# A change to a kernel

A Trainium2 kernel in raw Bass. Each change is traced through the code before it is run; then its result is given, and at the end why.

## The inputs

From the reference program:

~~~python
D_MODEL = 1024
BATCH = 1
SEQ = 256
DEPTH = 2
N_MIXERS = 2
N_A = (DEPTH + 1) // 2
N_B = DEPTH // 2
LRU_WIDTH = D_MODEL
N_LRU_BLOCKS = 4
LRU_BLOCK = LRU_WIDTH // N_LRU_BLOCKS
CONV_WIDTH = 4
LRU_C = 8.0
A_MIN = 0.9
A_MAX = 0.999
HEAD_DIM = 64
N_HEADS = D_MODEL // HEAD_DIM
Q_BLOCK = 128
D_FF = int(math.ceil(8 * D_MODEL / 3 / 256)) * 256
RMS_EPS = 1e-6
DEPTH_2 = 1
MOBA_HEADS = 8
MOBA_HEAD_DIM = 64
MOBA_WIDTH = MOBA_HEADS * MOBA_HEAD_DIM
MOBA_BLOCK = 256
MOBA_TOPK = 3
MOBA_QCHUNK = 128
HGRN_HEADS = 4
HGRN_KDIM = 128
HGRN_VDIM = 128
HGRN_WIDTH = HGRN_HEADS * HGRN_VDIM
HGRN_CHUNK = 64
LOG_DECAY_MASK = -1e4
EXP_CLIP = 30.0
REL_BUCKETS = 32
REL_MAX_DIST = 2048
PLE_DIM = 256
NEG_INF = -1e30
IN_COLS = (MOBA_WIDTH,) * 4 + (HGRN_HEADS * HGRN_KDIM,) * 2 + (HGRN_WIDTH,) * 2 + (D_MODEL,) * 2
IN_WIDTH = sum(IN_COLS)
_drawn_inputs = setup_inputs
def setup_inputs(seed=0):
    out = dict(first_inputs(seed))
    for name, value in second_inputs(seed + 1).items():
        if name != "x":
            out[name + "_2"] = value
    return out
def setup_inputs(seed=0):
    import zlib
    import numpy as np
    out = dict(_drawn_inputs(seed))
    spreads = {}
    factors = {'lru_gate_b': 8.0,
     'q_norm_gain_2': 8.0,
     'k_norm_gain_2': 8.0,
     'hgrn_out_gain_2': 4.085,
     'rel_bias_2': 5.824}
    for name, (base, spread) in spreads.items():
        noise = np.random.default_rng([zlib.crc32(name.encode()), seed]).standard_normal(out[name].shape)
        drawn = base * np.exp(spread * noise) if base else spread * noise
        out[name] = jnp.asarray(drawn.astype(out[name].dtype))
    for name, factor in factors.items():
        out[name] = (out[name] * factor).astype(out[name].dtype)
    return out
~~~

## The kernel

This version passes the check below. Parts that the changes do not touch are left out, as marked.

~~~python
import math
from contextlib import ExitStack
import concourse.bass as bass
from concourse import mybir
F32 = mybir.dt.float32
F32R = mybir.dt.float32r
U32 = mybir.dt.uint32
ALU = mybir.AluOpType
ACT = mybir.ActivationFunctionType
P = 128
S = 256
D = 1024
DT = D // P
FF = 2816
PAIR = 2 * S
# ... lines 16 to 58 left out
for _name, _n in (("ident", 128), ("mean_d", 128), ("anti", 128), ("suffix", 128), ("neg", 128),
# ... lines 60 to 76 left out
XT_BANKS = {key: n + 1 for n, key in enumerate(
# ... lines 78 to 96 left out
def build(nc, t, out):
    ctx = ExitStack()
    with ctx:
        def sb(name, shape, dt=F32):
            return ctx.enter_context(nc.sbuf_tensor(name, shape, dt))
        def sem(name):
# ... lines 103 to 119 left out
        def over(name, kb, shape, dt=F32):
            return nc.alloc_sbuf_tensor_at("a_" + name, shape, dt, offset=base + int(kb * 1024))
# ... lines 122 to 142 left out
        x_blocks = [over(f"x_blocks{n}", kb, [P, 4, 4, 2, 32]) for n, kb in enumerate((44, 12))]
        x_part = [over(f"x_part{n}", kb, [P, 4, S]) for n, kb in enumerate((48, 16))]
# ... lines 145 to 149 left out
        zz = [over(f"zz{n}", kb, [P, 4, 384]) for n, kb in enumerate((12, 52))]
        ee = over("ee", 18, [P, 4, 384])
        pos = over("pos", 24, [P, 4, 384])
        ww = over("ww", 30, [P, 4, 384])
        fail_sum = over("fail_sum", 58, [P, 2, 384])
        wt = over("w_t", 61, [P, 4, 384])
        past = over("past", 67, [P, 384])
        ohi = over("ohi", 36, [P, 4, PAIR], F32R)
        olo = over("olo", 44, [P, 4, PAIR], F32R)
        fb = over("fb", 0, [P, 2, PAIR])
        score = over("score", 0, [P, HGRN_HEADS * 2, P])
        qb = over("qb", 4, [P, 2, PAIR])
        kb = over("kb", 8, [P, 2, PAIR])
        cum = over("cum", 12, [P, 1024])
        vb = over("vb", 16, [P, 2, 512])
        cross = over("cross", 20, [P, HGRN_HEADS, P])
        mq = over("mq", 22, [P, 4, S])
        mk = over("mk", 26, [P, 4, S])
        mv = over("mv", 30, [P, 2, 512])
        e_odd = over("e_odd", 30, [P, 1024])
        e_even = over("e_even", 34, [P, 1024])
        qe = over("qe", 38, [P, 1024])
        ke = over("ke", 42, [P, 1024])
# ... lines 173 to 178 stand in the diff
        ones = over("ones", 74, [P, S])
        bg = over("bg", 50, [P, 2, PAIR])
        turned_x = [over(f"turned_x{n}", kb, [P, DT, P], F32R) for n, kb in enumerate((46, 50))]
        square_hi = [over(f"square_hi{n}", kb, [P, 1024], F32R) for n, kb in enumerate((12, 0))]
        square_lo = [over(f"square_lo{n}", kb, [P, 1024], F32R) for n, kb in enumerate((42, 4))]
        mean_r = over("mean_r", 75, [P, P], F32R)
        mean_vr = over("mean_vr", 75.5, [P, P], F32R)
        out_sq_hi = over("out_sq_hi", 12, [P, 1024], F32R)
        out_sq_lo = over("out_sq_lo", 30, [P, 1024], F32R)
        ga = over("ga", 22, [P, 4, PAIR])
        bias = over("bias", 54, [P, 8, S])
        gb = over("gb", 54, [P, 4, PAIR])
        ya = over("ya", 62, [P, 2, PAIR])
        yahi = over("yahi", 66, [P, 4, S], F32R)
        yalo = over("yalo", 70, [P, 4, S], F32R)
        ybhi = over("ybhi", 4, [P, 4, S], F32R)
        yblo = over("yblo", 8, [P, 4, S], F32R)
        mhi = over("mhi", 12, [P, DT, S], F32R)
        mlo = over("mlo", 34, [P, DT, S], F32R)
        ple = over("ple", 42, [P, 2, D])
        bank = [ctx.enter_context(nc.psum_tensor(f"bank{n}", [P, PAIR], F32)) for n in range(8)]
        bias_dram = nc.dram_tensor("bias_scratch", (8, 384), F32, kind="Internal").ap()
# ... lines 201 to 203 left out
        ident = cst("ident")
# ... lines 205 to 215 left out
        s_x = [sem(f"x_in{n}") for n in range(2)]
        s_ident, s_gain, s_par, s_const, s_p, s_relb = map(
            sem, ("ident_in", "gain_in", "par_in", "const_in", "p_in", "relb_in"))
        raw_full = [[sem(f"raw_full{n}_{half}") for half in range(2)] for n in range(RAWS)]
        hi_done, lo_dve = map(sem, ("hi_done", "lo_dve"))
        chunk_done = sem("chunk_done")
        banks_read = sem("banks_read")
        gain_t, gain_done, par_t, par_done, bkt_done, bkt_out, bias_in, p_t, p_hi, p_lo = map(
            sem, ("gain_t", "gain_done", "par_t", "par_done", "bkt_done", "bkt_out", "bias_in", "p_t", "p_hi",
                  "p_lo"))
        xt_mm, x_hi, x_lo, sq_ready, ms_ready, sd_ready, rt_ready, tok_ready, mean_ready, rs_ready, h2_ready = map(
            sem, ("xt_mm", "x_hi", "x_lo", "sq_ready", "ms_ready", "sd_ready", "rt_ready", "tok_ready",
                  "mean_ready", "rs_ready", "h2_ready"))
        bout_in, fgain_in, hg_ready = map(sem, ("bout_in", "fgain_in", "hg_ready"))
        sp_abs, tap_ready, rc_hi, rc_lo, sq_dve = map(
            sem, ("sp_abs", "tap_ready", "rc_hi", "rc_lo", "sq_dve"))
        first_t, first_hi, first_lo = map(sem, ("first_t", "first_hi", "first_lo"))
        w_first = [sem(f"w_first{n}") for n in range(4)]
        bias_rows = sem("bias_rows")
        bias_added = sem("bias_added")
        warm_ready = sem("warm_ready")
        sd_first, rt_first, x_scaled = map(sem, ("sd_first", "rt_first", "x_scaled"))
        s_turned, x_turned = map(sem, ("turned_masks_in", "x_turned"))
        lru_const, gate_mm, gate_read, a_ready, mult_ready, y_ready, y_hi, y_lo = map(
            sem, ("lru_const", "gate_mm", "gate_read", "a_ready", "mult_ready", "y_ready", "y_hi", "y_lo"))
        xt_blocks, xt_pool, xt_act = map(sem, ("xt_blocks", "xt_pool", "xt_act"))
        sig_ready, gt_blocks, gt_turned, gt_moved, g_hi, g_lo, acc_mm, acc_read = map(
            sem, ("sig_ready", "gt_blocks", "gt_turned", "gt_moved", "g_hi", "g_lo", "acc_mm", "acc_read"))
        z_mm, z_read, l_ready, pos_ready, past_t, past_ready, wt_mm, wt_read, arg_ready, w_ready, pv_mm, o_hi, o_lo = map(
            sem, ("z_mm", "z_read", "l_ready", "pos_ready", "past_t", "past_ready", "wt_mm", "wt_read", "arg_ready",
# ... lines 246 to 253 stand in the diff
            sem, ("f_in", "f_ready", "k_sig", "lv_sub", "lv_exp", "lv_ready", "lv_mm", "lv_read", "lv_zero"))
        yo_mm, yo_sq, yo_sq_lo, yo_mean, yo_sd, yo_read, yb_ready, yb_hi, yb_lo = map(
            sem, ("yo_mm", "yo_sq", "yo_sq_lo", "yo_mean", "yo_sd", "yo_read", "yb_ready", "yb_hi", "yb_lo"))
        mt_mm, m_ready, m_hi, m_lo, pg_mm, pg_sig, fin_ready, y_out = map(
            sem, ("mt_mm", "m_ready", "m_hi", "m_lo", "pg_mm", "pg_sig", "fin_ready", "y_out"))
        dve_own, act_own = sem("dve_own"), sem("act_own")
        w_in = t["lru_w_in"][0].rearrange("(k p) (c n) -> c p k n", p=P, n=S)
        w_gate = [t["lru_gate_w"][0][:, 2 * n:2 * n + 2].rearrange("g n (k p) d -> p g (n k) d", p=P)
                  for n in range(2)]
        w_lru_out = t["lru_w_out"][0].rearrange("(r k p) (c n) -> c r p k n", p=P, k=4, n=WIDE)
        w_ffn_in = t["ffn_w_in"].rearrange("l (r k p) (u q n) -> l q r u p k n", p=P, k=4, u=2, n=S)
        w_ffn_out = t["ffn_w_out"].rearrange("l (k p) (c n) -> l c p k n", p=P, n=WIDE)
        w_qkv = t["attn_w_qkv"][0].rearrange("(k p) (q c n) -> q c p k n", p=P, q=3, n=S)
        w_o = t["attn_w_o"][0].rearrange("(r k p) (c n) -> c r p k n", p=P, k=4, n=WIDE)
        w_mix_wide = t["w_in_2"][0].rearrange("(r k p) (c n) -> c r p k n", p=P, k=4, n=WIDE)
        w_mix = t["w_in_2"][0].rearrange("(k p) (c n) -> c p k n", p=P, n=S)
        w_up = {n: t[n][0].rearrange("(k p) (c n) -> c p k n", p=P, n=512)
                for n in ("w_up_a_2", "w_up_b_2")}
        w_out2 = t["w_out_2"][0].rearrange("(r k p) (c n) -> c r p k n", p=P, k=4, n=WIDE)
        w_ple = t["w_ple_2"][0].rearrange("(k p) n -> p k n", p=P)
        w_pg = t["w_ple_gate_2"][0].rearrange("(r k p) (c n) -> c r p k n", p=P, k=4, n=WIDE)
        block = ctx.enter_context(nc.Block())
# ... lines 276 to 383 left out
        def _(pe):
# ... lines 385 to 457 left out
            def values_wide(c, b, half, turned=False):
                if turned and half == 0:
                    pe.wait_ge(x_turned, 2)
# ... lines 461 to 471 left out
            def transposes(xn, j, count=None):
                for a in range(2):
                    if count is not None:
                        pe.wait_ge(banks_read, count + a + 1)
                    for m in range(2):
                        f0 = (2 * j + m) * P
                        last = nc.tensor.transpose(bank[X_BANKS[j]][:, m * S + a * P:m * S + (a + 1) * P],
                                                   h[:, a, f0:f0 + P], ident)
# ... lines 480 to 532 left out
            def first_transposes(a):
                for j in range(4):
                    for m in range(2):
# ... lines 536 to 538 left out
                        last = nc.tensor.transpose(bank[FIRST_BANKS[j][m]][:, m * S + a * P:m * S + (a + 1) * P],
                                                   scaled[:, a, f0:f0 + P], ident)
# ... lines 541 to 548 left out
            nc.tensor.transpose(bank[4][:, 0:16], prow[0:16, 0, :], ident[0:16, 0:16]).then_inc(gain_t, 1)
            first_transposes(0)
            first_transposes(1)
            def parameters():
                pe.wait_ge(s_par, 16 * 14)
                nc.tensor.transpose(bank[6][:, 0:N_A], prow[0:N_A, 0, :], ident[0:N_A, 0:N_A])
                nc.tensor.transpose(bank[6][:, N_A:N_A + N_B], prow[0:N_B, 1, :], ident[0:N_B, 0:N_B])\
                    .then_inc(par_t, 1)
            def p_transposes():
                pe.wait_ge(s_p, 16)
                pe.wait_ge(gate_read, 6)
                for m in range(2):
                    for a in range(2):
                        last = nc.tensor.transpose(bank[5][:, m * S + a * P:m * S + (a + 1) * P],
                                                   p_tok[:, a, m * P:(m + 1) * P], ident)
# ... lines 564 to 599 left out
            def ffn(layer):
                c0, _, b0 = STAGES[f"ffn_in{layer}"]
                xn = 1 + 2 * layer
                for p, (q, r) in enumerate(IN_ORDER):
# ... lines 604 to 653 left out
            def past_transposed():
                pe.wait_ge(s_const, 16)
                nc.tensor.transpose(bank[6][:, 0:P], cst("causal"), ident).then_inc(past_t, 1)
            def weight_transposes(g):
# ... lines 658 to 660 left out
                for n in range(4):
                    pe.wait_ge(w_ready, 4 * g + n + 1)
                    for d0, s0 in ((0, S), (P, 0), (S, P)):
                        last = nc.tensor.transpose(bank[4 + n][:, d0:d0 + P], ww[:, n, s0:s0 + P], ident)
# ... lines 665 to 693 left out
                columns(None, c + 2, qkv_bank(g, 2), xhi, xlo, tok=True, between=lambda g=g: logits(g),
                        after=4 if g == 1 else 2)
            o_h = ohi[:, :, :].rearrange("p a (b n) -> p (a b) n", n=S)
            o_l = olo[:, :, :].rearrange("p a (b n) -> p (a b) n", n=S)
            outputs_wide("attn_out", o_h, o_l, o_lo, 3,
                         {(0, 2): lambda: weight_transposes(GROUPS - 2), (1, 2): lambda: weighted_values(GROUPS - 2),
                          (2, 2): lambda: weight_transposes(GROUPS - 1), (3, 1): lambda: weighted_values(GROUPS - 1)})
            ffn(1)
            c0, _, b0 = STAGES["mix_in"]
            def head_squares(kind):
                pe.wait_ge(msq_lo, kind + 1)
                if kind == 0:
                    pe.wait_ge(mean_in, 1)
                if kind == 1:
                    pe.wait_ge(rs_ready, 3)
                for n in range(2):
                    cols = slice(n * PAIR, (n + 1) * PAIR)
                    nc.tensor.matmul(bank[4 + 2 * kind + n][:, :], mean_r[:, :], square_hi[kind][:, cols],
                                     start=True, stop=False)
                    last = nc.tensor.matmul(bank[4 + 2 * kind + n][:, :], mean_r[:, :], square_lo[kind][:, cols],
                                            start=False, stop=True)
                last.then_inc(mss, 1)
# ... lines 716 to 737 stand in the diff
                    hd = 4 * g + n
                    dst = bank[4][r0:r0 + 64, f * S:(f + 1) * S]
                    nc.tensor.matmul(dst, mv[:, 0, 64 * hd:64 * hd + 64], pt[:, n, 0:S],
                                     start=True, stop=False)
                    last = nc.tensor.matmul(dst[:, P:S], mv[:, 1, 64 * hd:64 * hd + 64],
                                            pt[:, n, S:384], start=False, stop=True)
                last.then_inc(mpv_mm, 1)
            def level(j):
                pe.wait_ge(lv_ready, j + 1)
                pair = 4 + 2 * (j % 2)
                if j >= 2:
                    pe.wait_ge(lv_read, j - 1)
                else:
                    pe.wait_ge(mpv_read, 2)
                m = LEVELS[j]
                q = qb[:, :, :].rearrange("p a n -> p (a n)") if j == 0 else qe
                k = kb[:, :, :].rearrange("p a n -> p (a n)") if j == 0 else ke
                for n in range(HGRN_HEADS):
                    cols = slice(n * P, (n + 1) * P)
                    if m == P:
                        last = nc.tensor.matmul(bank[pair][:, cols], k[:, n * S:n * S + P], q[:, n * S + P:(n + 1) * S],
                                                start=True, stop=True)
                    elif j == 0:
                        nc.tensor.matmul(bank[pair][:, cols], k[:, n * S:n * S + P], q[:, n * S:n * S + P],
                                         start=True, stop=True)
                        last = nc.tensor.matmul(bank[pair + 1][:, cols], turned_keys[:, n, :],
                                                q[:, n * S + P:(n + 1) * S], start=True, stop=True)
                    else:
                        late = q[:, n * S:(n + 1) * S].rearrange("p (b t) -> p b t", t=2 * m)[:, :, m:]
                        last = nc.tensor.matmul(bank[pair][:, cols], k[:, cols], late, start=True, stop=True)
                last.then_inc(lv_mm, 1)
            plan = {
                1: [lambda: factor_rows(1)],
# ... lines 771 to 780 stand in the diff
                plan[14 + j] = [lambda j=j: level(j)]
            for c in range(24):
                if c == 0:
                    first_two(c0, b0, 4)
                if c in MIX_WIDE:
                    half = MIX_WIDE[c][1]
                    values_wide(c0 + c, b0 + c - half, half, c in (10, 11))
                elif c > 1:
                    columns(None, c0 + c, b0 + c, xhi, xlo)
                for todo in plan.get(c, ()):
                    todo()
            def hgrn_outputs():
                pe.wait_ge(lv_read, len(LEVELS))
                for n in range(HGRN_HEADS):
                    dst = bank[4 + n // 2][:, n % 2 * S:(n % 2 + 1) * S]
                    v0, v1 = vb[:, 0, n * P:(n + 1) * P], vb[:, 1, n * P:(n + 1) * P]
                    nc.tensor.matmul(dst[:, 0:P], v0, score[:, 2 * n, :], start=True, stop=True)
                    nc.tensor.matmul(dst[:, P:S], v0, cross[:, n, :], start=True, stop=False)
                    last = nc.tensor.matmul(dst[:, P:S], v1, score[:, 2 * n + 1, :],
                                            start=False, stop=True)
                last.then_inc(yo_mm, 1)
            def hgrn_squares():
                pe.wait_ge(mean_in, 2)
# ... lines 804 to 820 left out
            def mixed_transposes(c):
                pe.wait_ge(m_ready, 2 * c + 2)
                for n in (2 * c, 2 * c + 1):
                    for m in range(2):
                        f0 = (2 * (n % 2) + m) * P
                        for a in range(2):
                            last = nc.tensor.transpose(bank[4 + n][:, m * S + a * P:m * S + (a + 1) * P],
                                                       ga[:, 2 * a + c, f0:f0 + P], ident)
# ... lines 829 to 906 left out
        def _(pool):
# ... lines 908 to 918 left out
                    nc.gpsimd.tensor_copy(whi[:, c % RING, part], raw[:, c % RAWS, part]).then_inc(hi_done, 1)
            def x_moves(xn, half):
                pool.wait_ge(xt_blocks, XT_BLOCKS[xn, half])
                for i in range(2):
                    rows = slice(32 * i, 32 * i + 32)
                    for f in range(4):
                        dst = x_part[xn % 2][32 * f:32 * f + 32].rearrange("p k (a n) -> p k a n", n=P)
                        last = nc.gpsimd.tensor_copy(dst[:, :, :, rows], x_blocks[xn % 2][rows, :, f])
                last.then_inc(xt_pool, 1)
            for layer in range(2):
                x_moves(1 + 2 * layer, 1)
                for q in range(FFN_PAIRS):
                    pool.wait_ge(gt_blocks, FFN_PAIRS * layer + q + 1)
                    if q >= 2:
                        pool.wait_ge(g_lo, FFN_PAIRS * layer + q - 1)
                    for i in range(2):
                        rows = slice(32 * i, 32 * i + 32)
                        for f in range(4):
                            dst = turned[q % 2][32 * f:32 * f + 32].rearrange("p m (a n) -> p m a n", n=P)
                            last = nc.gpsimd.tensor_copy(dst[:, :, :, rows], blocks[q % 2][rows, f::4])
                    last.then_inc(gt_turned, 1)
                x_moves(2 + 2 * layer, 0)
# ... lines 941 to 946 stand in the diff
            def link(ins):
                own[0] += 1
                ins.then_inc(act_own, 1)
                act.wait_ge(act_own, own[0])
            def split_part(c, n):
                width = CHUNK // parts(c)
                part = slice(n * width, (n + 1) * width)
                if c == 0:
                    act.wait_ge(w_first[n], 16)
                else:
                    act.wait_ge(raw_full[c % RAWS][n], landed(c))
                nc.scalar.activation(whi[:, c % RING, part], raw[:, c % RAWS, part], ACT.Copy).then_inc(hi_done, 1)
            def split(c):
                if c >= RING:
                    act.wait_ge(chunk_done, c - RING + 5)
                for n in range(parts(c)):
                    split_part(c, n)
            def ahead(c):
                if c + AHEAD < CHUNKS:
                    split(c + AHEAD)
            def pair(tensor, j):
                return tensor[:, 2 * j:2 * j + 2, :].rearrange("p a n -> p (a n)")
# ... lines 969 to 973 left out
            def x_moves(xn, half):
                act.wait_ge(xt_blocks, XT_BLOCKS[xn, half])
                for i in range(2, 4):
                    rows = slice(32 * i, 32 * i + 32)
                    for f in range(4):
                        dst = x_part[xn % 2][32 * f:32 * f + 32].rearrange("p k (a n) -> p k a n", n=P)
                        last = nc.scalar.activation(dst[:, :, :, rows], x_blocks[xn % 2][rows, :, f], ACT.Copy)
                last.then_inc(xt_act, 1)
            def norm_hi(xn, j):
# ... lines 983 to 996 left out
                if xn == 5:
                    nc.scalar.activation(pair(xhi, j), src[0][:, :], ACT.Copy).then_inc(x_hi, 1)
# ... lines 999 to 1064 left out
            def rec_hi(j):
                act.wait_ge(banks_read, STAGES["rec"][2] + j + 5)
                nc.scalar.activation(pair(rchi, j), rc[:, j, :], ACT.Copy).then_inc(rc_hi, 1)
# ... lines 1068 to 1105 left out
            def y_hi_of(n):
                act.wait_ge(y_ready, n + 1)
                nc.scalar.activation(pair(yhi, n), rc[:, n, :], ACT.Copy).then_inc(y_hi, 1)
# ... lines 1109 to 1149 left out
            nc.scalar.activation(phi[:, :, :].rearrange("p a n -> p (a n)"), bank[5][:, :],
                                 ACT.Copy).then_inc(p_hi, 1)
# ... lines 1152 to 1165 left out
            def ffn(layer):
# ... lines 1167 to 1177 left out
                def gate_hi(q):
# ... lines 1179 to 1181 left out
                    for i in range(2, 4):
                        rows = slice(32 * i, 32 * i + 32)
                        for f in range(4):
                            dst = turned[q % 2][32 * f:32 * f + 32].rearrange("p m (a n) -> p m a n", n=P)
                            last = nc.scalar.activation(dst[:, :, :, rows], blocks[q % 2][rows, f::4], ACT.Copy)
# ... lines 1187 to 1189 left out
                    nc.scalar.activation(ghi[:, q, :], turned[q % 2].rearrange("p m n -> p (m n)"), ACT.Copy)\
# ... lines 1191 to 1244 left out
            def whole(tensor):
                return tensor[:, :, :].rearrange("p a n -> p (a n)")
            def log_terms(g):
# ... lines 1248 to 1250 left out
                nc.scalar.activation(whole(pos), whole(z), ACT.Relu).then_inc(pos_ready, 1)
                link(nc.scalar.activation(whole(ee), whole(z), ACT.Abs))
            def log_ends(g):
                link(nc.scalar.activation(whole(ee), whole(ee), ACT.Exp, scale=-1.0))
# ... lines 1255 to 1263 left out
            def weight_copies(g):
                if g:
                    act.wait_ge(pv_mm, g)
                for n in range(4):
                    act.wait_ge(wt_mm, 4 * g + n + 1)
                    nc.scalar.activation(wt[:, n, :], bank[4 + n][:, 0:384], ACT.Copy).then_inc(wt_read, 1)
            def outputs(g):
                act.wait_ge(pv_mm, g + 1)
                nc.scalar.activation(ohi[:, g, :], bank[4][:, :], ACT.Copy).then_inc(o_hi, 1)
            for g in range(GROUPS):
                for q in range(3):
# ... lines 1275 to 1285 left out
                    if (g, q) == (0, 1):
                        act.wait_ge(s_const, 16)
                        nc.scalar.activation(mean_r[:, :], cst("mean_head"), ACT.Copy).then_inc(mean_in, 1)
                        nc.scalar.activation(mean_vr[:, :], cst("mean_v"), ACT.Copy).then_inc(mean_in, 1)
# ... lines 1290 to 1308 left out
            norm_hi(3, 0)
            norm_hi(3, 1)
            norm_wide(3, c0, b0)
            ffn(1)
            c0, _, b0 = STAGES["mix_in"]
            def sigmoid_to_tmp(c, src):
                act.wait_ge(banks_read, b0 + c + 5)
                nc.scalar.activation(xg[:, c % 2, :], src, ACT.Sigmoid).then_inc(gate_sig, 1)
            def head_square(kind):
                act.wait_ge(banks_read, b0 + 2 * kind + 2 + 4)
                src, dst = ((mq, e_even), (mk, qe))[kind]
                nc.scalar.activation(dst[:, :], whole(src), ACT.Square).then_inc(msq, 1)
                act.wait_ge(msq, kind + 1)
                nc.scalar.activation(square_hi[kind][:, :], dst[:, :], ACT.Copy).then_inc(msq_hi, 1)
            def head_root(kind):
                act.wait_ge(mss, kind + 1)
                dst = (e_even, qe)[kind]
                for n in range(2):
                    ins = nc.scalar.activation(dst[:, n * PAIR:(n + 1) * PAIR],
                                               bank[4 + 2 * kind + n][:, :], ACT.Ln, bias=eps)
                link(ins)
                nc.scalar.activation(dst[:, :], dst[:, :], ACT.Exp, scale=-0.5).then_inc(msd, 1)
# ... lines 1331 to 1347 stand in the diff
                nc.scalar.activation(lf[:, :], lf[:, :], ACT.Exp, scale=-1.0)
                link(nc.scalar.activation(lf_b[:, :], lf_b[:, :], ACT.Exp))
            def decay_ln():
                for n in range(HGRN_HEADS):
                    nc.scalar.activation(lf_b[:, n * S:(n + 1) * S], lf_b[:, n * S:(n + 1) * S], ACT.Ln,
                                         scale=lbv[:, n:n + 1], bias=1.0)
                nc.scalar.activation(lf[:, :], lf[:, :], ACT.Ln, bias=1.0).then_inc(f_ready, 1)
            def level(j):
                e = (e_even, e_odd)[j % 2]
                act.wait_ge(lv_sub, j)
                link(nc.scalar.activation(e[:, :], e[:, :], ACT.Abs))
                nc.scalar.activation(e[:, :], e[:, :], ACT.Exp, scale=-1.0).then_inc(lv_exp, 1)
            def split_out(n, ready, src, dst, done):
                act.wait_ge(ready, n + 1)
                nc.scalar.activation(dst, src, ACT.Copy).then_inc(done, 1)
            def gate(tensor, c, j):
                act.wait_ge(banks_read, b0 + c + 5)
# ... lines 1365 to 1371 stand in the diff
                if c == 2:
                    head_square(0)
                if c == 4:
                    head_root(0)
                if c == 5:
                    head_root(1)
                if c == 7:
                    moba_exp(0)
                if c == 8:
                    decay_exp()
# ... lines 1382 to 1395 stand in the diff
                    sigmoid_to_tmp(12, ag[:, 0, :])
                    sigmoid_to_tmp(13, ag[:, 1, :])
                    for n in range(4):
                        gate(ga, 16 + n, n // 2 + 2 * (n % 2))
                if c == 23:
                    for n in range(2):
                        split_out(n, ya_ready, ya[:, n, :], pair(yahi, n), ya_hi)
                    sigmoid_to_tmp(14, bg[:, 0, :])
                    sigmoid_to_tmp(15, bg[:, 1, :])
                    for n in range(4):
                        gate(gb, 20 + n, n // 2 + 2 * (n % 2))
            act.wait_ge(yo_mm, 1)
            for n in range(2):
                cols = slice(n * PAIR, (n + 1) * PAIR)
                nc.scalar.activation(e_even[:, cols], bank[4 + n][:, :], ACT.Square).then_inc(yo_sq, 1)
                nc.scalar.activation(out_sq_hi[:, cols], bank[4 + n][:, :], ACT.Square).then_inc(yo_sq, 1)
            nc.scalar.preload_act_table_set("natural_log_exp_and_others")
            act.wait_ge(yo_mean, 1)
            for n in range(2):
                ins = nc.scalar.activation(qe[:, n * PAIR:(n + 1) * PAIR], bank[6 + n][:, :],
                                           ACT.Ln, bias=eps)
            link(ins)
# ... lines 1418 to 1464 left out
        def _(dve):
# ... lines 1466 to 1486 left out
            def whole(tensor):
                return tensor[:, :, :].rearrange("p a n -> p (a n)")
# ... lines 1489 to 1527 left out
            def factor_diagonal(n):
                for a in range(2):
                    ins = nc.vector.tensor_scalar(diag[:, a, :], ident, tok(n, a), None, ALU.mult)
# ... lines 1531 to 1739 left out
            nc.vector.tensor_tensor(whole(plo), bank[5][:, :], whole(phi).bitcast(F32),
                                    ALU.subtract).then_inc(p_lo, 1)
            def output_bias(a):
                dve.wait_ge(bout_in, 16)
                nc.vector.tensor_tensor(h[:, a, :], h[:, a, :], whole(xg), ALU.add).then_inc(bias_added, 1)
# ... lines 1745 to 1879 left out
            for g in range(GROUPS):
                for q in range(3):
# ... lines 1882 to 1897 left out
                    if g and q == 0:
                        evacuate_planes(c, b, whole(qa[:, g % 2]), 0.125)
                    if g and q == 1:
                        evacuate_planes(c, b, whole(ka[:, g % 2]))
                    if g == q == 0:
                        dve.wait_ge(chunk_done, c + 5)
                        nc.vector.scalar_tensor_tensor(out=whole(qa[:, g % 2]), in0=bank[b % 4][:, :],
                                                       scalar=0.125, in1=rs[:, :], op0=ALU.mult,
                                                       op1=ALU.mult).then_inc(banks_read, 1)
                    if g == 0 and q == 1:
                        evacuate(None, c, b, whole(ka[:, g % 2]))
# ... lines 1909 to 1940 left out
                link(nc.vector.tensor_tensor(tensor[:, j, :], tensor[:, j, :], xg[:, c % 2, :], ALU.mult))
            def token_gates(c, dst, n):
                dve.wait_ge(chunk_done, c0 + c + 5)
                for a in range(2):
                    nc.vector.tensor_scalar(dst[:, 2 * a + n, :], bank[(b0 + c - 1 + a) % 4][:, :], tok(5, a), None,
                                            ALU.mult).then_inc(banks_read, 1)
            def token_values(c, dst, factors):
                dve.wait_ge(chunk_done, c0 + c + 5)
                for m in range(2):
                    nc.vector.tensor_scalar(dst[:, m, :], bank[(b0 + c - 1 + m) % 4][:, :], factors[m], None, ALU.mult)\
                        .then_inc(banks_read, 1)
            def head_square_lo(kind):
                dve.wait_ge(msq_hi, kind + 1)
                nc.vector.tensor_tensor(square_lo[kind][:, :], (e_even, qe)[kind][:, :],
                                        square_hi[kind][:, :].bitcast(F32), ALU.subtract).then_inc(msq_lo, 1)
            def head_norm(kind):
                src, den, gain = ((mq, e_even, q_gain), (mk, qe, col("k_gain")))[kind]
                dve.wait_ge(msd, kind + 1)
                nc.vector.scalar_tensor_tensor(out=whole(src), in0=whole(src), scalar=gain,
                                               in1=den[:, :], op0=ALU.mult, op1=ALU.mult)\
                    .then_inc(mn_ready, 1)
            def moba_max(g):
# ... lines 1963 to 1969 stand in the diff
                            in1=bias[:, 4 * g + n, o0:S], scale=1.0, scalar=3.0 * MASKED,
                            op0=ALU.add, op1=ALU.max, accum_out=mx[:, k:k + 1])
                link(ins)
                nc.vector.tensor_scalar(nmx, mx, -1.0, None, ALU.mult).then_inc(nm_ready, 1)
            def moba_scale(g):
# ... lines 1975 to 1984 stand in the diff
            def decay_start():
                nc.vector.tensor_scalar(lf_b[:, :], whole(fb), -1.0, EXP_CLIP, ALU.mult, ALU.min)\
                    .then_inc(f_in, 1)
            def decay_sum():
                dve.wait_ge(f_ready, 1)
                nc.vector.memset(ones[:, :], 1.0)
                link(nc.vector.scalar_tensor_tensor(out=lf[:, :], in0=whole(fb), scalar=0.0,
                                                    in1=lf[:, :], op0=ALU.min, op1=ALU.subtract))
                link(nc.vector.tensor_tensor(lf[:, :], lf[:, :], lf_b[:, :], ALU.add))
                for n in range(HGRN_HEADS):
                    ins = nc.vector.tensor_tensor_scan(cum[:, n * S:(n + 1) * S], ones[:, :],
                                                       lf[:, n * S:(n + 1) * S], 0.0, ALU.mult, ALU.add)
                link(ins)
            def decay_keys():
                dve.wait_ge(k_sig, 1)
                for n in range(HGRN_HEADS):
                    k = whole(kb)[:, n * S:(n + 1) * S]
                    ins = nc.vector.tensor_scalar(k, k, omlb[:, n:n + 1], None, ALU.mult)
                link(ins)
                nc.vector.memset(whole(score), 0.0).then_inc(lv_zero, 1)
            def heads(x):
                return x.rearrange("p (h n) -> p h n", n=S)
            def turn_keys():
                nc.vector.tensor_copy(turned_keys, heads(whole(kb))[:, :, S - 1:P - 1:-1]).then_inc(lv_ready, 1)
# ... lines 2009 to 2017 left out
            def level_factors(j):
# ... lines 2019 to 2022 left out
                if LEVELS[j] == P:
                    def half(x, a):
                        return x.rearrange("p (h a n) -> p h a n", a=2, n=P)[:, :, a, :]
                    pairs = [(half(qe[:, :], 1), half(whole(qb), 1), half(e[:, :], 1)),
                             (half(ke[:, :], 0), half(whole(kb), 0), half(e[:, :], 0))]
                else:
# ... lines 2029 to 2034 left out
                    pairs = [(late(qe[:, :]), late(whole(qb)), late(e[:, :]))]
                    for dst, tokens in ((both[:, :, :, 0:m], slice(0, P)), (both[:, :, :, m:], slice(S - 1, P - 1, -1))):
                        rows = slice(0, m) if tokens.step is None else slice(m, 2 * m)
                        pairs.append((dst, *(blocks(heads(x)[:, :, tokens])[:, :, :, rows]
                                             for x in (whole(kb), e[:, :]))))
# ... lines 2040 to 2042 left out
            def level_read(j):
                dve.wait_ge(lv_mm, j + 1)
                pair0 = 4 + 2 * (j % 2)
                if LEVELS[j] == P:
                    nc.vector.tensor_copy(whole(cross), bank[pair0][:, :]).then_inc(lv_read, 1)
                    return
                if j == 0:
                    dve.wait_ge(lv_zero, 1)
                    dve.wait_ge(s_turned, 16 * 7)
                else:
                    dve.wait_ge(lv_read, j)
                m = LEVELS[j]
                for a in range(2):
                    dst = score[:, :, :].rearrange("p (h a) n -> p h a n", a=2)[:, :, a, :]
                    if j == 0:
                        mask = (cst("ident"), cst("anti"))[a].bitcast(U32).rearrange("p (o n) -> p o n", o=1)\
                            .broadcast_to([P, HGRN_HEADS, P])
                        new = bank[pair0 + a][:, :].rearrange("p (h n) -> p h n", n=P)
                    else:
                        dst = dst.rearrange("p h (b t) -> p h b t", t=2 * m)[:, :, :, m:]
                        new = bank[pair0][:, :].rearrange("p (h a b t) -> p h a b t", a=2, h=HGRN_HEADS, t=m)[:, :, a]
                        mask = cst("levels", 1024)[:, j * P + a * P // 2:j * P + (a + 1) * P // 2].bitcast(U32)
                        mask = (mask[:, ::-1] if a else mask).rearrange("p (o b t) -> p o b t", o=1, t=m)\
                            .broadcast_to([P, HGRN_HEADS, P // (2 * m), m])
                    ins = nc.vector.copy_predicated(dst, mask, new)
                ins.then_inc(lv_read, 1)
# ... lines 2069 to 2082 stand in the diff
                    silu(9, qb, 1, 2)
                b = b0 + c
                if c == 4:
                    head_norm(0)
                if c == 6:
                    head_norm(1)
                if c == 7:
                    moba_max(0)
                if c == 8:
# ... lines 2092 to 2097 stand in the diff
                if c == 14:
                    moba_out(1)
                    turn_keys()
                j = c - 14
                if j >= 1:
                    level_read(j - 1)
                    if j + 2 < len(LEVELS):
                        level_start(j + 2)
                    if j + 1 < len(LEVELS):
                        level_factors(j + 1)
                if c == 1:
                    factor_rows(1)
                    evacuate(None, c0, b0, pair(mq, 0))
                if c == 5:
                    final_norm()
                if c == 0:
                    continue
                if c < 2:
                    evacuate(None, c0 + c, b, pair(mq, c))
                elif c < 4:
                    if c == 2:
                        head_square_lo(0)
                    evacuate(None, c0 + c, b, pair(mk, c - 2))
# ... lines 2121 to 2140 left out
                if c == 22:
                    silu(12, ag, 0, 3)
                    silu(13, ag, 1, 4)
                    dve.wait_ge(mpv_read, 2)
# ... lines 2145 to 2161 left out
            for n in range(HGRN_HEADS):
                cols = slice(n * S, (n + 1) * S)
                ins = nc.vector.scalar_tensor_tensor(
                    out=ke[:, cols], in0=bank[4 + n // 2][:, n % 2 * S:(n % 2 + 1) * S],
                    scalar=col("hgrn_gain", n), in1=whole(bg)[:, cols], op0=ALU.mult, op1=ALU.mult)
# ... lines 2167 to 2249 left out
def constants():
# ... lines 2251 to 2256 left out
    put("ident", k == q)
# ... lines 2258 to 2266 left out
    for n, m in enumerate(LEVELS[1:-1]):
# ... lines 2268 to 2296 left out
~~~

## The check

Each version is built for the chip and then run in the instruction-level simulator with its race detector on. The run must end, and the outputs must be finite and agree with the reference within bounds. A version can fail by a data race, a semaphore race, a deadlock, NaN or inf, wrong values, a read of memory that it has not written, or a refusal by the build. The simulator fills memory that was never written with NaN and refuses most reads of bytes that still belong to an earlier tile. The race detector takes semaphore waits and drains, with what follows from them, as order. Queue order serves between TensorE's matmuls and transposes, except in the row-tile case below; on another engine it does not order a compute instruction's write after an earlier compute instruction's read, whatever the distance. It also counts as data races, when nothing orders them, two engines on one PSUM bank and 32-partition quadrant, reads included; two matmuls from different row tiles of one tiling mode into one bank and quadrant; and two Pool instructions in which different Q7 cores both read or both write the same 16 partitions, the cores being counted from each operand's start partition. A wait on an engine's compute instruction covers its earlier compute instructions. Most reads of SBUF or PSUM bytes last written under another tensor's name are refused, padding included.

## Change 1, to the kernel above

~~~diff
--- before.py
+++ after.py
@@ -173,6 +173,7 @@
         turned_keys = ke[:, 2 * PAIR - HGRN_HEADS * P:].rearrange("p (h n) -> p h n", n=P)
         pp_ = over("probs", 34, [P, 4, 384])
         pt = over("probs_t", 40, [P, 4, 384])
+        p_blocks = [over(f"p_blocks{n}", kb, [P, 12, 4, 32]) for n, kb in enumerate((8, 54))]
         ag = over("ag", 46, [P, 2, PAIR])
         lf = over("log_f", 66, [P, 1024])
         lf_b = over("log_f_b", 70, [P, 1024])
@@ -246,8 +247,8 @@
                   "w_ready", "pv_mm", "o_hi", "o_lo"))
         msq, msq_hi, msq_lo, mss, msd, mn_ready, mean_in = map(
             sem, ("msq", "msq_hi", "msq_lo", "mss", "msd", "mn_ready", "mean_in"))
-        sc_mm, sc_read, nm_ready, p_exp, p_ready, pt_mm, pt_read, mpv_mm, mpv_read = map(
-            sem, ("sc_mm", "sc_read", "nm_ready", "p_exp", "p_ready", "pt_mm", "pt_read",
+        sc_mm, nm_ready, p_exp, p_ready, p_turned, p_pool, p_act, mpv_mm, mpv_read = map(
+            sem, ("sc_mm", "nm_ready", "p_exp", "p_ready", "p_turned", "p_pool", "p_act",
                   "mpv_mm", "mpv_read"))
         gate_sig, ya_ready, ya_hi, ya_lo = map(sem, ("gate_sig", "ya_ready", "ya_hi", "ya_lo"))
         f_in, f_ready, k_sig, lv_sub, lv_exp, lv_ready, lv_mm, lv_read, lv_zero = map(
@@ -716,22 +717,19 @@
             def moba_scores(g):
                 pe.wait_ge(mn_ready, 2)
                 if g:
-                    pe.wait_ge(mpv_read, g)
+                    pe.wait_ge(nm_ready, g)
                 for n in range(4):
                     r0, f = 64 * (n % 2), 2 * g + n // 2
                     q, k = mq[r0:r0 + 64, f, :], mk[r0:r0 + 64, f, :]
-                    nc.tensor.matmul(bank[4 + n][:, 0:S], q[:, P:S], k, start=True, stop=True)
-                    nc.tensor.matmul(bank[4 + n][:, S:384], q[:, 0:P], k[:, 0:P], start=True, stop=True)\
+                    nc.tensor.matmul(bank[4 + n][:, P:384], q[:, P:S], k, start=True, stop=True)
+                    nc.tensor.matmul(bank[4 + n][:, 0:P], q[:, 0:P], k[:, 0:P], start=True, stop=True)\
                         .then_inc(sc_mm, 1)
-            def moba_transposes(g):
-                for n in range(4):
-                    pe.wait_ge(p_ready, 4 * g + n + 1)
-                    for d0, s0 in ((0, S), (P, 0), (S, P)):
-                        last = nc.tensor.transpose(bank[4 + n][:, d0:d0 + P], pp_[:, n, s0:s0 + P], ident)
-                    last.then_inc(pt_mm, 1)
             def moba_values(g):
-                for n in range(4):
-                    pe.wait_ge(pt_read, 4 * g + n + 1)
+                pe.wait_ge(p_pool, g + 1)
+                pe.wait_ge(p_act, g + 1)
+                pe.wait_ge(nm_ready, 2)
+                if g:
+                    pe.wait_ge(mpv_read, g)
                 pe.wait_ge(banks_read, b0 + 6 + 4)
                 for n in range(4):
                     r0, f = 64 * (n % 2), n // 2
@@ -771,10 +769,8 @@
                 3: [lambda: head_squares(0)],
                 4: [lambda: head_squares(1)],
                 6: [lambda: moba_scores(0)],
-                8: [lambda: moba_transposes(0)],
-                9: [lambda: moba_values(0)],
-                10: [lambda: moba_scores(1)],
-                12: [lambda: moba_transposes(1)],
+                9: [lambda: moba_scores(1)],
+                10: [lambda: moba_values(0)],
                 13: [lambda: moba_values(1)],
             }
             for j in range(len(LEVELS)):
@@ -941,6 +937,18 @@
             pool.wait_ge(x_lo, 20)
             for n, x in enumerate((xhi, xlo)):
                 nc.gpsimd.tensor_copy(turned_x[n][:, :, :], x[:, :, S - 1:P - 1:-1]).then_inc(x_turned, 1)
+            pool.wait_ge(x_turned, 2)
+            for g in range(2):
+                pool.wait_ge(p_turned, g + 1)
+                if g:
+                    pool.wait_ge(mpv_mm, g)
+                    pool.wait_ge(p_pool, g)
+                for i in range(3):
+                    for j in range(4):
+                        dst = pt[32 * j:32 * j + 32].rearrange("p h (d n) -> p (h d) n", n=P)
+                        last = nc.gpsimd.tensor_copy(dst[:, :, 32 * i:32 * i + 32],
+                                                     p_blocks[g][32 * i:32 * i + 32, :, j, :])
+                last.then_inc(p_pool, 1)
         @block.scalar
         def _(act):
             own = [0]
@@ -1331,17 +1339,20 @@
             def moba_exp(g):
                 act.wait_ge(nm_ready, g + 1)
                 for n in range(4):
-                    for m, (s0, s1) in enumerate(((0, S), (S, 384))):
+                    for m, (s0, s1) in enumerate(((P, 384), (0, P))):
                         col = 2 * n + m
                         ins = nc.scalar.activation(pp_[:, n, s0:s1], pp_[:, n, s0:s1], ACT.Exp,
                                                    bias=nmx[:, col:col + 1],
                                                    accum_out=sm[:, col:col + 1])
                         ins.then_inc(p_exp, 1)
-            def moba_copies(g):
-                for n in range(4):
-                    act.wait_ge(pt_mm, 4 * g + n + 1)
-                    nc.scalar.activation(pt[:, n, :], bank[4 + n][:, 0:384], ACT.Copy)\
-                        .then_inc(pt_read, 1)
+            def moba_moves(g):
+                act.wait_ge(p_turned, g + 1)
+                if g:
+                    act.wait_ge(mpv_mm, g)
+                for j in range(4):
+                    dst = pt[32 * j:32 * j + 32].rearrange("p h (d n) -> p (h d) n", n=P)
+                    last = nc.scalar.activation(dst[:, :, 96:128], p_blocks[g][96:128, :, j, :], ACT.Copy)
+                last.then_inc(p_act, 1)
             def decay_exp():
                 act.wait_ge(f_in, 1)
                 link(nc.scalar.activation(lf[:, :], whole(fb), ACT.Abs))
@@ -1365,7 +1376,7 @@
                 nc.scalar.activation(tensor[:, j, :], tensor[:, j, :], ACT.Sigmoid).then_inc(gate_sig, 1)
             for c in range(24):
                 if c == 9:
-                    moba_copies(0)
+                    moba_moves(0)
                 if c == 4:
                     head_square(1)
                 ahead(c0 + c)
@@ -1382,14 +1393,14 @@
                 if c == 9:
                     decay_ln()
                 if c == 10:
+                    moba_exp(1)
+                    act.wait_ge(p_pool, 1)
                     nc.scalar.activation(whole(kb), whole(fb), ACT.Sigmoid, scale=-1.0).then_inc(k_sig, 1)
                     sigmoid_to_tmp(8, qb[:, 0, :])
                     sigmoid_to_tmp(9, qb[:, 1, :])
                     nc.scalar.preload_act_table_set("natural_log_exp_and_others")
-                if c == 11:
-                    moba_exp(1)
-                if c == 13:
-                    moba_copies(1)
+                if c == 12:
+                    moba_moves(1)
                 if c >= 14 and c - 13 < len(LEVELS):
                     level(c - 13)
                 if c == 22:
@@ -1963,7 +1974,7 @@
                 dve.wait_ge(bias_in, 16)
                 for n in range(4):
                     dve.wait_ge(sc_mm, 4 * g + n + 1)
-                    for m, (s0, s1, o0) in enumerate(((0, S, 0), (S, 384, P))):
+                    for m, (s0, s1, o0) in enumerate(((P, 384, 0), (0, P, P))):
                         k = 2 * n + m
                         ins = nc.vector.tensor_tensor_reduce(
                             out=pp_[:, n, s0:s1], in0=bank[4 + n][:, s0:s1],
@@ -1975,10 +1986,13 @@
                 dve.wait_ge(p_exp, 8 * (g + 1))
                 link(nc.vector.reciprocal(rsm, sm))
                 for n in range(4):
-                    for m, (s0, s1) in enumerate(((0, S), (S, 384))):
+                    for m, (s0, s1) in enumerate(((P, 384), (0, P))):
                         ins = nc.vector.tensor_scalar(pp_[:, n, s0:s1], pp_[:, n, s0:s1],
                                                       rsm[:, 2 * n + m:2 * n + m + 1], None, ALU.mult)
                     ins.then_inc(p_ready, 1)
+                dve.wait_ge(p_ready, 4 * g + 4)
+                nc.vector.transpose(p_blocks[g][:, :, :, :].rearrange("p e f n -> p (e f) n"),
+                                    whole(pp_).rearrange("p (b n) -> p b n", n=32)).then_inc(p_turned, 1)
             def moba_out(g):
                 dve.wait_ge(mpv_mm, g + 1)
                 nc.vector.tensor_copy(ya[:, g, :], bank[4][:, :]).then_inc(mpv_read, 1)
@@ -2069,14 +2083,13 @@
             for c in range(24):
                 if c == 8:
                     moba_scale(0)
+                if c == 10:
+                    moba_max(1)
                 if c == 11:
-                    moba_max(1)
-                if c == 12:
+                    moba_out(0)
                     moba_scale(1)
                 if c == 4:
                     head_square_lo(1)
-                if c == 10:
-                    moba_out(0)
                 ahead(c0 + c)
                 if c == 12:
                     silu(8, qb, 0, 1)
@@ -2092,6 +2105,8 @@
                     read(b0 + 7)
                     decay_start()
                 if c == 10:
+                    dve.wait_ge(p_pool, 1)
+                    dve.wait_ge(p_act, 1)
                     decay_sum()
                 if c == 12:
                     decay_keys()
~~~

### Trace

1. Hunks in order, without judgement.
 - `p_blocks`: two [P,12,4,32] fp32 buffers, 6144 bytes each, at 8–14 and 54–60 KiB.
 - Semaphores: `sc_read`, `pt_mm`, `pt_read` go; `p_turned`, `p_pool`, `p_act` come.
 - PE: score columns move to P:384 and 0:P; `moba_scores(1)` waits `nm_ready`; the PE transposes go; `moba_values` has new waits.
 - Plan: scores(1) at 9, values(0) at 10, values(1) at 13.
 - Pool: twelve moves per group into `pt`.
 - ACT: exp slices swapped; `moba_moves` replaces `moba_copies`; exp(1) at c 10, moves(1) at c 12; the `kb` sigmoid waits `p_pool`.
 - DVE: slices swapped; a 32x32 transpose into `p_blocks`; max(1) at c 10, out(0) and scale(1) at c 11; two waits before `decay_sum`.

2. Do the values still land in the right places? `bank[4 + n][:, P:384]` holds the second query half against keys 0–255, and 0:P the first half against keys 0–127. `moba_max` pairs (P,384) with bias 0:S and (0,P) with bias P:S, as before under the old offsets. `sm`/`nmx` columns stay 2n and 2n+1. So each 128-column group d of `pp_` is (q0,k0), (q1,k0), (q1,k1). The old transposes placed exactly these at 0, P and S of `pt`, and `pt[:, n, 0:S]` with `mv` half 0, then `S:384` with half 1, matches.

3. Block transpose: `p_blocks[32i+a, e, f, c] = pp_[32i+c, 128e+32f+a]`, with 48 = 12·4 blocks. The wanted value is `pt[32j+a, e, 32i+c] = pp_[32i+c, 128e+32j+a]`, that is f = j. The move `p_blocks[g][32*i:32*i+32, :, j, :]` into partitions 32j, columns 32i is that element. Pool has i = 0..2, ACT 96:128. All of `pt` is written, in disjoint columns. The Trainium skill's VectorE page gives the DVE transpose as independent 32×32 blocks; both operands are fp32 in SBUF.

4. Pool operands are SBUF only. Every move starts on a multiple of 32 and spans 32 partitions, so counted from the start partition the same two cores serve each 16-partition group each time. The second group waits `mpv_mm` ≥ 1 and `p_pool` ≥ 1. The final `last.then_inc(p_pool, 1)` covers the earlier eleven moves.

5. PSUM banks 4–7. scores(1) overwrites scores(0) after `nm_ready` ≥ 1. That increment follows `link(ins)` on the last reduction, so all four banks have been read. values(0) writes bank 4 after scores(1) in queue order and after `nm_ready` ≥ 2, when the second reads are done. values(1) waits `mpv_read` ≥ 1. `level` still waits `mpv_read` ≥ 2. ACT no longer reads these banks for MoBA's probabilities. Each pair of score matmuls uses disjoint columns and no accumulation, so the second `start=True` clears only bits nobody needs.

6. Deadlock, trip by trip. PE c 9: scores(1) needs `nm_ready` 1, from DVE c 7. DVE c 8: scale(0) needs `p_exp` 8, from ACT c 7, then gives `p_turned` 1. Pool and ACT c 9 move. DVE c 10: max(1) needs `sc_mm` 8, from PE c 9. PE c 10: values(0) needs `p_pool` 1, `p_act` 1, `nm_ready` 2, all available without PE's later work. ACT c 10: exp(1) gives `p_exp` 16. DVE c 11: out(0) needs `mpv_mm` 1, then scale(1). ACT c 12 and Pool move; PE c 13 uses `p_pool` 2, `p_act` 2. DVE's `decay_sum` at c 10 needs `p_pool`, `p_act` and `f_ready`, and ACT has issued its part by c 9. No cycle appears.

7. Overlay at 8–14 KiB. `cum` (12–16) is written by DVE after `p_pool` 1 and `p_act` 1. Before that, `square_hi[0]` (12–16) was read by DVE and PE; `mss`, ACT's root and `msd` bring this back to DVE in `head_norm(0)`. `kb` is written by ACT after `p_pool` 1, which covers Pool's reads. Does anything cover ACT's own reads of `p_blocks[0][96:128]` in moves(0)? Same-queue order does not count for a write after a read, and no `p_act` wait stands there. The chain must come through `nm_ready` ≥ 2 in exp(1).

8. That chain: ACT at c 9 runs moves(0), then `ahead(c0 + c)`, whose split increments `hi_done` for chunk c0+9+AHEAD. DVE at c 9 runs its own `ahead(c0 + c)`, and then max(1) at c 10 gives `nm_ready` 2. A DVE low-part subtraction of that chunk reads the `whi` ACT just wrote, so it must wait for that `hi_done`, which covers the earlier moves. DVE's `ahead` body is left out; the printed lines show its call, the `hi_done`/`lo_dve` pair and its position. Nothing printed contradicts the chain.

9. The same question for `pp_`: DVE's transpose in scale(0) reads it and max(1) rewrites it on DVE. `sc_mm` 5–8 rests only on `nm_ready` 1, which is older than the transpose. ACT's moves(0) waits `p_turned` 1 before the c 9 split, so the `hi_done` wait of step 8 also covers the transpose. Both orders rest on that one omitted wait.

10. Small buffers. `nmx` and `mx` are rewritten after DVE waited `p_exp` 8, which covers ACT's reads and follows DVE's own reads. `sm` is rewritten by exp(1) after `nm_ready` 2, later than the reciprocal. `rsm` is rewritten after `dve.wait_ge(p_ready, 4 * g + 4)`, which also orders the scaled `pp_` before the transpose.

11. Overlay at 54–60 KiB. `bias` is last read in max(1); scale(1) waits `p_exp` 16, which follows `nm_ready` 2, before the transpose overwrites it. `turned_x1` ends at 54. `gb` is filled from c 21, after out(1) waited `mpv_mm` 2 and so both moves. `pt` (40–46) overlies `qe` and `square_lo[0]`; their readers precede `p_turned` 1 through `head_norm(1)` and the `mss` chain. `pt` for group 1 is written after `mpv_mm` 1 on both engines. Closed, also for names: `kb`, `cum` and `gb` are rewritten under their own names before being read.

12. ACT c 10: exp(1) now precedes the sigmoids. The scalar page says the back end puts a load before any activation that needs another set, so values stand; the `preload` after the sigmoids remains.

13. Weighing: the riskiest accesses are ACT's write of `kb` over its own unfinished reads and DVE's rewrite of `pp_` after the transpose. Both are closed if DVE's c 9 `ahead` waits for ACT's c 9 split, as its data need implies. The alternative would be a data race. Layout, banks and waits otherwise hold, so the forecast is a pass.

Verdict before the run: it passes the check (chance of passing: 75 in 100).

### Result

The version passed the check. It also gave the right result on a Trainium2 chip.

## Why change 1 passed

A near version failed with a data race:

~~~text
RaceCondition: Serialization hazard (Pool instruction with Q7 core 2 writing SBUF partitions 32-47 then Pool instruction with Q7 core 0 writing SBUF partitions 32-47): the earlier instruction is Pool instruction #232 and engine Pool is only synchronized with Pool instructions through #230 when the current instruction issues; two Q7 cores both reading, or both writing, the same 16 SBUF partitions at the same time can corrupt data and hang the Pool engine (seen on trn2 hardware). Make the Pool engine wait for the earlier instruction's completion before it issues the current one.
Earlier instruction:
[cut]
~~~

From that version to this one:

~~~diff
--- before.py
+++ after.py
@@ -938,8 +938,10 @@
             for n, x in enumerate((xhi, xlo)):
                 nc.gpsimd.tensor_copy(turned_x[n][:, :, :], x[:, :, S - 1:P - 1:-1]).then_inc(x_turned, 1)
+            pool.wait_ge(x_turned, 2)
             for g in range(2):
                 pool.wait_ge(p_turned, g + 1)
                 if g:
                     pool.wait_ge(mpv_mm, g)
+                    pool.wait_ge(p_pool, g)
                 for i in range(3):
                     for j in range(4):
~~~

Deciding rule, from the message and the settled core count: Pool must wait for an earlier Pool instruction's completion before another core writes the same 16 partitions. The GPSIMD page likewise says consecutive Pool instructions are no barrier between cores.

The place most easily broken is the seam between the `turned_x` copies and the new moves. Each copy writes `turned_x[n][:, :, :]` from partition 0, so core 2 writes 32-47. The second move (i = 0, j = 1) starts its destination at partition 32, so core 0 writes 32-47.

`pool.wait_ge(p_turned, g + 1)` waits for DVE and, in the printed lines, does not follow from the copies: `x_turned` is awaited only on PE, in `values_wide` at c 10. The added `pool.wait_ge(x_turned, 2)` makes Pool wait for both copies.

The near version lacked that line. Its message names core 2, then core 0, both writing 32-47; #232 is not a 32-partition move, since such a move uses only cores 0 and 1; it fits a copy, and the copies are the last 128-partition Pool instructions printed before the moves. Moves among themselves keep one core per 16 partitions.

The other differing line, `pool.wait_ge(p_pool, g)`, looks already implied: `mpv_mm` follows PE's `pe.wait_ge(p_pool, g + 1)`. No run of a version with only one of the two lines is shown. On the chip only the passing version is reported as run.

The trace in hindsight. Step 4 is nearest: it counted cores from the start partition, but compared the moves only with one another. It never set them against the 128-partition `turned_x` copies ahead of them on Pool, nor quoted `pool.wait_ge(x_turned, 2)`, so the main risk was left unexamined; step 13 ranked `kb` and `pp_` instead.

Steps 8 and 9 rested on the left-out body of DVE's `ahead`. The pass shows that the race detector found those two orders closed, without showing by which wait.

To carry over. When Pool instructions with destinations starting at partitions other than 0 are added after Pool instructions spanning 128 partitions, count the Q7 cores from each operand's start across that seam and look for a Pool wait on the earlier instruction's completion.
